# Filler matmuls on the tensor engine in two waits: at the start of the differential-attention pipeline and in the middle of turning the attention output

A Trainium2 kernel in raw Bass, reviewed for correctness before it was run.

## The reference

~~~python
import math
import jax, jax.numpy as jnp
from jax import lax
import numpy as np
D_MODEL = 1024
BATCH = 1
SEQ = 512
DEPTH = 1
DEC_BATCH = 1
DEC_SEQ = 64
PAST_LEN = 256
CHUNK = 64
Q_BLOCK = 128
A_QK_DIM = 64
A_V_DIM = 2 * A_QK_DIM
A_HEADS = D_MODEL // 256
A_WIDTH = A_HEADS * A_V_DIM
B_DIM = 64
B_HEADS = D_MODEL // 128
B_WIDTH = B_HEADS * B_DIM
MIX_WIDTH = A_WIDTH + B_WIDTH
IN_SPLITS = [A_WIDTH, 2 * A_WIDTH, 3 * A_WIDTH, 3 * A_WIDTH + B_WIDTH, 3 * A_WIDTH + 2 * B_WIDTH]
IN_COLS = 3 * A_WIDTH + 3 * B_WIDTH
N_EXPERTS = 64
TOP_K = 6
N_GROUPS = 8
TOPK_GROUPS = 4
EXPERTS_PER_GROUP = N_EXPERTS // N_GROUPS
D_EXPERT = D_MODEL // 4
D_SHARED = D_MODEL // 4
ROUTED_SCALE = 2.5
EPS = 1e-6
NEG_INF = -1e30
kernel_name = "hymba_diffattn_stickbreak_moe_adaln_stream_step"
def rms(x):
    xf = x.astype(jnp.float32)
    y = xf * lax.rsqrt(jnp.mean(xf * xf, axis=-1, keepdims=True) + EPS)
    return y.astype(x.dtype)
def lambda_init_of(layer):
    return 0.8 - 0.6 * math.exp(-0.3 * layer)
def alibi_slopes():
    return jnp.exp2(-8.0 * (jnp.arange(A_HEADS, dtype=jnp.float32) + 1.0) / A_HEADS)
def diff_attention(q, k, v, qpos, kpos, lam):
    s = jnp.einsum('bqhmd,bkhmd->bmhqk', q, k).astype(jnp.float32) * (A_QK_DIM ** -0.5)
    dist = jnp.abs(qpos[:, None] - kpos[None, :]).astype(jnp.float32)
    bias = -alibi_slopes()[:, None, None] * dist
    visible = (kpos[None, :] // CHUNK) <= (qpos[:, None] // CHUNK)
    s = jnp.where(visible, s + bias, NEG_INF)
    p = jax.nn.softmax(s, axis=-1)
    w = p[:, 0] - lam * p[:, 1]
    return jnp.einsum('bhqk,bkhd->bqhd', w.astype(v.dtype), v)
def stick_breaking(q, k, v, qpos, kpos):
    z = jnp.einsum('bqhd,bkhd->bhqk', q, k).astype(jnp.float32) * (B_DIM ** -0.5)
    before = kpos[None, :] < qpos[:, None]
    log_keep = jnp.where(before, jax.nn.log_sigmoid(-z), 0.0)
    rev = lax.cumsum(log_keep, axis=3, reverse=True)
    after = jnp.concatenate([rev[..., 1:], jnp.zeros_like(rev[..., :1])], axis=-1)
    a = jnp.where(before, jnp.exp(jax.nn.log_sigmoid(z) + after), 0.0)
    return jnp.einsum('bhqk,bkhd->bqhd', a.astype(v.dtype), v)
def sweep_queries(fn, q, qpos):
    b, t = q.shape[:2]
    if t % Q_BLOCK != 0 or t <= Q_BLOCK:
        return fn(q, qpos)
    nb = t // Q_BLOCK
    qb = jnp.moveaxis(q.reshape((b, nb, Q_BLOCK) + q.shape[2:]), 1, 0)
    pb = qpos.reshape(nb, Q_BLOCK)
    out = lax.map(lambda blk: fn(blk[0], blk[1]), (qb, pb))
    out = jnp.moveaxis(out, 0, 1)
    return out.reshape((b, t) + out.shape[3:])
def moe_ffn(h, p):
    t = h.shape[0]
    scores = jax.nn.sigmoid((h @ p['w_router']).astype(jnp.float32))
    sel = scores + p['b_router'].astype(jnp.float32)
    group_score = lax.top_k(sel.reshape(t, N_GROUPS, EXPERTS_PER_GROUP), 2)[0].sum(-1)
    _, gidx = lax.top_k(group_score, TOPK_GROUPS)
    gkeep = jnp.any(gidx[..., None] == jnp.arange(N_GROUPS), axis=-2)
    sel = jnp.where(jnp.repeat(gkeep, EXPERTS_PER_GROUP, axis=-1), sel, NEG_INF)
    _, eidx = lax.top_k(sel, TOP_K)
    wts = jnp.take_along_axis(scores, eidx, axis=-1)
    wts = wts / jnp.sum(wts, axis=-1, keepdims=True) * ROUTED_SCALE
    comb = jnp.sum((eidx[..., None] == jnp.arange(N_EXPERTS)) * wts[..., None], axis=-2)
    g = jnp.einsum('td,edf->tef', h, p['w_gate'])
    u = jnp.einsum('td,edf->tef', h, p['w_up'])
    a = jax.nn.silu(g) * u * comb[..., None].astype(h.dtype)
    routed = jnp.einsum('tef,efd->td', a, p['w_down'])
    shared = (jax.nn.silu(h @ p['w_sg']) * (h @ p['w_su'])) @ p['w_sd']
    return routed + shared
def trunk_layer(x, c, past, layer, p):
    b, t, _ = x.shape
    mod = jax.nn.silu(c) @ p['w_ada'] + p['b_ada']
    sh1, sc1, g1, sh2, sc2, g2 = jnp.split(mod, 6, axis=-1)
    h = rms(x) * (1 + sc1[:, None]) + sh1[:, None]
    proj = h @ p['w_in']
    qa, ka, va, qb, kb, vb = jnp.split(proj, IN_SPLITS, axis=-1)
    ka = ka.reshape(b, t, A_HEADS, 2 * A_QK_DIM)
    va = va.reshape(b, t, A_HEADS, A_V_DIM)
    kb = kb.reshape(b, t, B_HEADS, B_DIM)
    vb = vb.reshape(b, t, B_HEADS, B_DIM)
    new_rows = (ka, va, kb, vb)
    if past is None:
        pos0 = 0
        ka_all, va_all, kb_all, vb_all = ka, va, kb, vb
    else:
        pk_a, pv_a, pk_b, pv_b = past
        pos0 = pk_a.shape[1]
        ka_all = jnp.concatenate([pk_a, ka], axis=1)
        va_all = jnp.concatenate([pv_a, va], axis=1)
        kb_all = jnp.concatenate([pk_b, kb], axis=1)
        vb_all = jnp.concatenate([pv_b, vb], axis=1)
    qpos = pos0 + jnp.arange(t, dtype=jnp.int32)
    kpos = jnp.arange(pos0 + t, dtype=jnp.int32)
    lam_init = lambda_init_of(layer)
    lp = p['lam'].astype(jnp.float32)
    lam = jnp.exp(jnp.sum(lp[0] * lp[1])) - jnp.exp(jnp.sum(lp[2] * lp[3])) + lam_init
    qa5 = qa.reshape(b, t, A_HEADS, 2, A_QK_DIM)
    ka5 = ka_all.reshape(b, pos0 + t, A_HEADS, 2, A_QK_DIM)
    oa = sweep_queries(lambda qq, pp: diff_attention(qq, ka5, va_all, pp, kpos, lam), qa5, qpos)
    oa = rms(oa) * p['g_sub_a'] * (1.0 - lam_init)
    qb4 = qb.reshape(b, t, B_HEADS, B_DIM)
    ob = sweep_queries(lambda qq, pp: stick_breaking(qq, kb_all, vb_all, pp, kpos), qb4, qpos)
    ob = rms(ob) * p['g_sub_b']
    o = jnp.concatenate([oa.reshape(b, t, A_WIDTH), ob.reshape(b, t, B_WIDTH)], axis=-1) @ p['w_out']
    x = x + g1[:, None] * o
    h2 = rms(x) * (1 + sc2[:, None]) + sh2[:, None]
    x = x + g2[:, None] * lax.map(lambda hs: moe_ffn(hs, p), h2)
    return x, new_rows
def setup_inputs(seed: int = 0) -> dict:
    key = jax.random.key(seed)
    ks = jax.random.split(key, 26)
    f32 = jnp.float32
    nrm = lambda k, shape, s: jax.random.normal(k, shape, f32) * s
    d = D_MODEL
    return {
        'x_prompt': nrm(ks[0], (BATCH, SEQ, d), 1.0),
        'x_sample': nrm(ks[1], (DEC_BATCH, DEC_SEQ, d), 1.0),
        'cache_a_k': nrm(ks[2], (DEPTH, DEC_BATCH, PAST_LEN, A_HEADS, 2 * A_QK_DIM), 1.0),
        'cache_a_v': nrm(ks[3], (DEPTH, DEC_BATCH, PAST_LEN, A_HEADS, A_V_DIM), 1.0),
        'cache_b_k': nrm(ks[4], (DEPTH, DEC_BATCH, PAST_LEN, B_HEADS, B_DIM), 1.0),
        'cache_b_v': nrm(ks[5], (DEPTH, DEC_BATCH, PAST_LEN, B_HEADS, B_DIM), 1.0),
        'c_prompt': nrm(ks[6], (BATCH, d), 1.0),
        'c_sample': nrm(ks[7], (DEC_BATCH, d), 1.0),
        'w_ada': nrm(ks[8], (DEPTH, d, 6 * d), 0.5 * d ** -0.5),
        'b_ada': nrm(ks[9], (DEPTH, 6 * d), 0.02),
        'w_in': nrm(ks[10], (DEPTH, d, IN_COLS), d ** -0.5),
        'lam_params': nrm(ks[11], (DEPTH, 4, A_QK_DIM), 0.1),
        'g_sub_a': 1.0 + nrm(ks[12], (DEPTH, A_V_DIM), 0.02),
        'g_sub_b': 1.0 + nrm(ks[13], (DEPTH, B_DIM), 0.02),
        'w_out': nrm(ks[14], (DEPTH, MIX_WIDTH, d), MIX_WIDTH ** -0.5),
        'w_router': nrm(ks[15], (DEPTH, d, N_EXPERTS), d ** -0.5),
        'b_router': nrm(ks[16], (DEPTH, N_EXPERTS), 0.01),
        'w_gate': nrm(ks[17], (DEPTH, N_EXPERTS, d, D_EXPERT), d ** -0.5),
        'w_up': nrm(ks[18], (DEPTH, N_EXPERTS, d, D_EXPERT), d ** -0.5),
        'w_down': nrm(ks[19], (DEPTH, N_EXPERTS, D_EXPERT, d), D_EXPERT ** -0.5),
        'w_shared_gate': nrm(ks[20], (DEPTH, d, D_SHARED), d ** -0.5),
        'w_shared_up': nrm(ks[21], (DEPTH, d, D_SHARED), d ** -0.5),
        'w_shared_down': nrm(ks[22], (DEPTH, D_SHARED, d), D_SHARED ** -0.5),
        'g_final': 1.0 + nrm(ks[23], (d,), 0.02),
    }
def reference(x_prompt, x_sample, cache_a_k, cache_a_v, cache_b_k, cache_b_v, c_prompt, c_sample,
              w_ada, b_ada, w_in, lam_params, g_sub_a, g_sub_b, w_out, w_router, b_router,
              w_gate, w_up, w_down, w_shared_gate, w_shared_up, w_shared_down, g_final):
    xp, xs = x_prompt, x_sample
    rows_p, rows_s = [], []
    for l in range(DEPTH):
        p = {'w_ada': w_ada[l], 'b_ada': b_ada[l], 'w_in': w_in[l], 'lam': lam_params[l],
             'g_sub_a': g_sub_a[l], 'g_sub_b': g_sub_b[l], 'w_out': w_out[l],
             'w_router': w_router[l], 'b_router': b_router[l], 'w_gate': w_gate[l],
             'w_up': w_up[l], 'w_down': w_down[l], 'w_sg': w_shared_gate[l],
             'w_su': w_shared_up[l], 'w_sd': w_shared_down[l]}
        xp, rp = trunk_layer(xp, c_prompt, None, l, p)
        xs, rs = trunk_layer(xs, c_sample, (cache_a_k[l], cache_a_v[l], cache_b_k[l], cache_b_v[l]), l, p)
        rows_p.append(rp)
        rows_s.append(rs)
    y_prompt = rms(xp) * g_final
    y_sample = rms(xs) * g_final
    new_a_k_p = jnp.stack([r[0] for r in rows_p])
    new_a_v_p = jnp.stack([r[1] for r in rows_p])
    new_b_k_p = jnp.stack([r[2] for r in rows_p])
    new_b_v_p = jnp.stack([r[3] for r in rows_p])
    new_a_k_s = jnp.stack([r[0] for r in rows_s])
    new_a_v_s = jnp.stack([r[1] for r in rows_s])
    new_b_k_s = jnp.stack([r[2] for r in rows_s])
    new_b_v_s = jnp.stack([r[3] for r in rows_s])
    return (y_prompt, y_sample, new_a_k_p, new_a_v_p, new_b_k_p, new_b_v_p, new_a_k_s, new_a_v_s, new_b_k_s, new_b_v_s)
_drawn_inputs = setup_inputs
def setup_inputs(seed=0):
    import zlib
    import numpy as np
    out = dict(_drawn_inputs(seed))
    spreads = {}
    factors = {'cache_b_k': 3.176, 'g_sub_a': 4.39, 'g_sub_b': 3.524, 'g_final': 2.908}
    for name, (base, spread) in spreads.items():
        noise = np.random.default_rng([zlib.crc32(name.encode()), seed]).standard_normal(out[name].shape)
        drawn = base * np.exp(spread * noise) if base else spread * noise
        out[name] = __import__('jax').numpy.asarray(drawn.astype(out[name].dtype))
    for name, factor in factors.items():
        out[name] = (out[name] * factor).astype(out[name].dtype)
    return out
~~~

## The kernel before

This version passed the check below.

Parts that the change does not touch are left out, as marked.

~~~python
from contextlib import ExitStack
import concourse.bass as bass
from concourse import mybir
F32 = mybir.dt.float32
I32 = mybir.dt.int32
U32 = mybir.dt.uint32
ALU = mybir.AluOpType
ACT = mybir.ActivationFunctionType
AX = mybir.AxisListType.X
P = 128
D = 1024
KC = D // P
TP, TS = 512, 64
T = TP + TS
TH = T // 2
NT = TP // P + 1
ROWS = [P, P, P, P, TS]
PAST = 256
PT = PAST // P
HA, HB = 4, 8
DB = 64
NE, NG, EG = 64, 8, 8
TOPK, TOPG = 6, 4
FE = 256
EPS = 1e-6
BIG = 1e30
LAM0 = 0.8 - 0.6
ADA_FIRST = 4
SLOT = 64
NI = NE + T * TOPK // SLOT
IC = NI + 4
YK = 8
YP = 4
NONE = 1 << 14
def build(nc, x_prompt, x_sample, cache_a_k, cache_a_v, cache_b_k, cache_b_v, c_prompt, c_sample, w_ada, b_ada,
# ... lines 36 to 38 left out
    with ctx:
        sem = lambda name: ctx.enter_context(nc.semaphore(name))
        N_ARENA = 53000
        arena = ctx.enter_context(nc.sbuf_tensor("arena", [P, N_ARENA], F32))
        bank = [ctx.enter_context(nc.psum_tensor(f"bank{i}", [P, 512], F32)) for i in range(8)]
# ... lines 44 to 60 left out
        G_OUT = 6 + 12 - ADA_FIRST
# ... lines 62 to 66 left out
        X = at(a_x, NT, D)
        HT = at(a_h, KC, T)
        OA = at(a_h, NT, D)
        RING = [at(a_ring + 4096 * i, KC, 512) for i in range(3)]
        QT = at(a_att, KC, T)
        OT = QT
        a_kt = a_att + KC * T
        KT = at(a_kt, KC, T)
        a_ckt = a_kt + KC * T
        CKT = at(a_ckt, KC, PAST)
        a_v = a_ckt + KC * PAST
        V = at(a_v, NT, D)
        XN = V
        CV = at(a_v + NT * D, PT, D)
        BIAS = at(a_tmp, HA, 512)
        KO = [at(a_tmp + o, 512) for o in (2048, 2560, 3072, 5632, 6144, 6656)]
        CK = at(a_tmp + 3584, PT, D)
        a_keep = take(1536)
        SE = [at(a_tmp + 3584, 2, 512), at(a_tmp + 4608, 2, 512), at(a_keep, 2, 512)]
        JUNK = SE[2].rearrange("p a b -> p (a b)")
        WT = at(a_tmp + 5632, 2, 512)
        LK = at(a_tmp, 2, 1536)
        LS = [at(a_tmp + 6144 + 384 * i, 3, P) for i in range(2)]
        AT = at(a_tmp + 3072, 2, 1536)
        H2S = at(a_tmp, NT, D)
        SA = at(a_keep, 2, T)
        r_free = (G_OUT + 2) % 3
        r_late = [i for i in range(3) if i != r_free]
        NS = 5
        DN = [at(a_att + 4096 + 2048 * i, 2, D) for i in (3, 0, 1, 2)] + [at(a_tmp + 5120, 2, D)]
        gu_base = [a_ring + 4096 * r_late[0], a_att, a_ring + 4096 * r_late[1], a_ring + 4096 * r_free, a_h]
        GUE = [at(b, 2, KC, FE) for b in gu_base]
        GE = [w[:, 0, :, :] for w in GUE]
        UE = [w[:, 1, :, :] for w in GUE]
        WSG, WSD = RING[r_free], DN[0]
        HG = [at(a_tmp + 512 * i, 512) for i in range(2)]
        YO = [at(a_tmp + 1024 + 512 * i, 512) for i in range(2)]
        HGT = at(a_tmp + 2048, 4, 2, SLOT)
        HGS = at(a_tmp + 2560, 512)
        SI = at(a_tmp + 4224, P)
        AC = at(a_tmp + 4352, P)
        AE = at(a_tmp + 4480, 2, SLOT)
        G1 = at(a_tmp + 5120, 2, D)
        G2 = at(a_tmp + 5120, 2, D)
        GF = at(a_tmp + 3200, D)
        IDENT = at(take(P), P)
        NTRI = at(take(P), P)
        NONES = at(take(P), P)
        UP = at(take(P), P)
        ONES = at(take(P), P)
        SMT = at(take(66), 66)
        ADA_LATER = 12 - ADA_FIRST
        CTS = at(take(KC * (30 + 2 * ADA_LATER)), KC, 30 + 2 * ADA_LATER)
        CT = CTS[:, :, 2 * ADA_LATER - 2:]
        MR = at(take(512), 512)
        SELQ = at(take(2 * ADA_LATER), 2 * ADA_LATER)
        FIRST = 512 * ADA_FIRST
        ADA_AT = [a_att + FIRST * i for i in range(5)] + [a_v + NT * D, a_tmp + FIRST, a_tmp + 2 * FIRST]
        ADA = [at(b, FIRST) for b in ADA_AT]
        MOD = at(take(96), 48, 2)
        WR = at(take(KC * NE), KC, NE)
        BR = at(take(NE), NE)
        SQ = at(a_keep + 1024, 512)
        GA = at(take(2), 2)
        SS = at(take(NT), NT)
        RS = at(take(NT), NT)
        HALF = at(take(60), NT, 12)
        SUMS = at(take(NT * HA * 2), NT, HA, 2)
        MINS = at(take(6), 3, 2)
        CO = at(take(3), 3, 1)
        OS = at(take(60), NT, 12)
        OR = at(take(60), NT, 12)
        LAM = at(take(2), 2)
        NLAM = at(take(1), 1)
        SMALL = at(take(P), P)
        IDX = at(take(2 * IC), 2, IC, dt=U32)
        ICUR = at(take(4), 4, dt=U32)
        START = at(take(NE + 2), NE + 2, dt=I32)
        W6 = at(take(NT * YK), NT, YK)
        LPX = at(a_keep + 1024, 256)
        LPM = at(a_keep + 1280, 128)
# ... lines 148 to 155 left out
        SC = rt(NT, NE)
        SEL = rt(NT, NE)
        G8 = rt(NT * NG, 8)
        GS = rt(NT, 12)
        GTOP = rt(NT, 8)
        GREP = rt(NT, 8)
        GOUT = rt(NT, 12)
        KEEP = rt(NT, NG)
        NEGK = rt(NT, NG)
        SELX = rt(NT, NE + 2)
        ETOP = rt(NT, 8)
        EREP = rt(NT, 8)
        EOUT = rt(NT, NE + 2)
        M = rt(NT, NE)
        LT = at(a_tmp + 6144, 256)
        MS = at(a_tmp + 5120, NT + 1, NE)
        COMB = rt(NT, NE)
        DEN = rt(NT)
        RDEN = rt(NT)
        NB_I = rt(NE, dt=I32)
        NB_J = rt(NE, dt=I32)
        NB = rt(NE)
        ZE = rt(NE)
        INC = rt(NE)
        STF = rt(NE + 2)
        SB = rt(NE)
        SL = rt(NT, NE)
        S8 = rt(NT, 8)
        SIDX = rt(NT, 8, dt=I32)
        COLI = rt(NT, 8, dt=I32)
        PLI = rt(NT, 8, dt=I32)
        COLF = rt(NT, 8)
        PLF = rt(NT, 8)
        RECI = rt(NT, 8, dt=I32)
        RECF = rt(NT, 8)
        ITEMS = rt(IC)
        PLACES = rt(SLOT)
        oh_base = r0[0]
        OHI = [rt(TOPK, IC) for _ in range(2)]
        OHP = [rt(TOPK, SLOT) for _ in range(2)]
        EJ = at(a_tmp + 4736, TOPK, NE)
        DIAG = at(a_tmp + 2048, 2, YP, P)
        YB = [[(0, at(a_ring, TOPK, D))],
# ... lines 199 to 206 left out
        h2_rows = nc.dram_tensor("h2_rows", (T, D), F32, kind="Internal").ap()
        y_rows = nc.dram_tensor("y_rows", (T * YK, D), F32, kind="Internal").ap()
# ... lines 209 to 251 left out
        G_IN = 0
        groups = [[(cols(in_v, n), 0, 512)] for n in range(6)]
        G_ADA = len(groups)
# ... lines 255 to 263 left out
        KEYS = [P, 2 * P, 3 * P, 4 * P, PAST + TS]
        BOFF = [384, 256, 128, 0, 128]
        UNITS = [(i, h) for i in range(NT) for h in range(HA)]
        ZO = [0, 512, 896, 1152]
        ZW = [512, 384, 256, 128]
        ZS = [(0, 512), (512, 384), (896, 384)]
# ... lines 270 to 273 left out
        WOB = [(0, 1), (2, 3), (5, 6), (0, 1)]
        SGB = [(2, 3), (0, 1), (4, 5), (6, 7)]
        SDB = [(0, 1), (2, 3), (4, 5), (6, 7), (0, 0)]
# ... lines 277 to 281 left out
        def _(sp):
# ... lines 283 to 343 left out
            with sp.Fori(0, (NE - NS) // NS - 1) as g:
                for j in range(NS):
                    refill(g * NS + (j + NS), j, True)
            for e in range((NE - NS) // NS * NS, NE - NS):
                refill(e, e % NS, True)
            first = sp.value_load(START[0:1, NE - NS:NE - NS + 1], min_val=1, max_val=NI)
            sp.wait_ge(dn_done, first + 1)
# ... lines 351 to 373 left out
        def _(pool):
# ... lines 375 to 382 left out
            pool.memset(NONES, -1.0)
            pool.memset(ONES, 1.0)
            chain(pool.memset(HALF, -0.5))
            pool.affine_select(out=IDENT, in_=IDENT, compare_op=ALU.not_equal, fill=1.0, base=0, pattern=[[-1, P]], channel_multiplier=1)
            pool.affine_select(out=NTRI, in_=NTRI, compare_op=ALU.is_ge, fill=0.0, base=0, pattern=[[-1, P]], channel_multiplier=1)
            pool.affine_select(out=UP, in_=UP, compare_op=ALU.is_gt, fill=0.0, base=0, pattern=[[1, P]], channel_multiplier=-1)
            pool.iota(BIAS[:, 0, :], pattern=[[-1, 512]], base=384, channel_multiplier=1, allow_small_or_imprecise_dtypes=True).then_inc(pool_c, 1)
            pool.wait_ge(ms_ready, 1)
            pool.tensor_tensor(RS, SS, HALF[:, 0, 0:NT], ALU.pow).then_inc(rs_ready, 1)
# ... lines 392 to 418 left out
                pool.wait_ge(lk_ready, 3 * h + 2)
                pool.wait_ge(ls_ready, 2 * h + 1)
                pool.tensor_tensor(ls[:, 1, :], lk[:, ZO[1] + P:ZO[1] + 2 * P], lk[:, ZO[2]:ZO[2] + P], ALU.add)
                pool.tensor_tensor(ls[:, 2, :], lk[:, ZO[1] + 2 * P:ZO[1] + 3 * P], ls[:, 0, :], ALU.add).then_inc(ls_ready, 1)
            def masks(h):
                for s in range(3):
                    pool.wait_ge(eb_done, 3 * h + s + 1)
                    if h < HB:
                        blocks = [ZO[j] for j in ([2, 3], [1], [0])[s]]
                        for o in blocks:
                            v = AT[:, h % 2, o:o + P]
                            last = pool.affine_select(out=v, in_=v, compare_op=ALU.is_gt, fill=0.0, base=0, pattern=[[1, P]], channel_multiplier=-1)
                        last.then_inc(at_ready, 1)
                    elif s == 0:
                        v = AT[0:TS, h % 2, 1024:1536].rearrange("p (h q) -> p h q", q=TS)
                        pool.affine_select(out=v, in_=v, compare_op=ALU.is_gt, fill=0.0, base=0, pattern=[[0, HB], [1, TS]], channel_multiplier=-1).then_inc(at_ready, 1)
            for p in range(HB // 2):
                later_logs(2 * p)
                later_logs(2 * p + 1)
                masks(2 * p)
                masks(2 * p + 1)
                if p == 0:
                    pool.wait_ge(osa_ready, 1)
                    pool.tensor_tensor(OR[:, :, 0:HA], OS[:, :, 0:HA], HALF[:, :, 0:HA], ALU.pow).then_inc(ora_ready, 1)
                else:
                    b_rms(2 * p - 2)
                    b_rms(2 * p - 1)
            b_rms(HB - 2)
            b_rms(HB - 1)
            masks(HB)
            b_rms(HB)
            for t in range(NT):
                pool.wait_ge(ms_ready, 2 + t)
                pool.tensor_tensor(RS[:, t:t + 1], SS[:, t:t + 1], HALF[:, 0, 0:1], ALU.pow).then_inc(rs_ready, 1)
            pool.wait_ge(tr_done, 27)
            pool.wait_ge(logit_done, 1)
            pool.iota(RECI, pattern=[[2 * P * YK, NT], [2, 8]], base=-NONE, channel_multiplier=2 * YK)
            pool.iota(ITEMS, pattern=[[1, IC]], base=0, channel_multiplier=0, allow_small_or_imprecise_dtypes=True)
            chain(pool.iota(PLACES, pattern=[[1, SLOT]], base=0, channel_multiplier=0, allow_small_or_imprecise_dtypes=True))
            pool.tensor_copy(RECF, RECI).then_inc(rec_ready, 1)
            pool.wait_ge(sidx_ready, 1)
            for t in (0, 2):
                if t:
                    pool.wait_ge(oh_done, TOPK * (t - 1))
                for k in range(TOPK):
                    pool.tensor_scalar(OHI[0][:, k, :], ITEMS, COLF[:, t, k:k + 1], None, ALU.is_equal).then_inc(ohi_ready, 1)
            pool.wait_ge(h2_stored, 16 * NT)
            pool.memset(HG[0], 0.0)
            chain(pool.memset(HG[1], 0.0))
            pool.wait_ge(idx_ready, 1)
            pairs = pool.value_load(START[0:1, NE + 1:NE + 2], min_val=1, max_val=NI // 2)
            h2_halves = h2_rows.rearrange("t (h d) -> (t h) d", h=2)
            y_halves = y_rows.rearrange("t (h d) -> (t h) d", h=2)
            def gather(i, x, column):
                pool.tensor_copy(ICUR[:, x:x + 1], column).then_inc(cur_tok, 1)
                pool.wait_ge(cur_tok, i + 1)
                pool.sem_inc(pool_mark)
                pool.indirect_dma_start(HG[x], None, h2_halves, bass.IndirectOffsetOnAxis(ap=ICUR[:, x:x + 1], axis=0),
                                        bounds_check=2 * T - 1, oob_is_err=False).then_inc(gathered[x], 16)
            def scatter(i, x):
                pool.tensor_copy(ICUR[:, 2 + x:3 + x], IDX[:, 1, bass.ds(i, 1)]).then_inc(cur_row, 1)
                pool.wait_ge(cur_row, i + 1)
                pool.sem_inc(pool_mark)
                pool.indirect_dma_start(y_halves, bass.IndirectOffsetOnAxis(ap=ICUR[:, 2 + x:3 + x], axis=0), YO[x], None,
                                        bounds_check=2 * T * YK - 1, oob_is_err=False).then_inc(scattered[x], 16)
            gather(0, 0, IDX[:, 0, 1:2])
            gather(1, 1, IDX[:, 0, 2:3])
            pool.wait_ge(yo_ready, 1)
            for x in range(2):
                pool.indirect_dma_start(y_halves, bass.IndirectOffsetOnAxis(ap=IDX[:, 1, 0:1], axis=0), YO[x], None,
                                        bounds_check=2 * T * YK - 1, oob_is_err=False).then_inc(scattered[x], 16)
            pool.wait_ge(hg_staged, 1)
            gather(2, 0, IDX[:, 0, 3:4])
            with pool.Fori(0, pairs) as g:
                for x in range(2):
                    i = g * 2 + x
                    pool.wait_ge(hg_staged, i + 2)
                    pool.sem_inc(pool_mark)
                    gather(i + 3, 1 - x, IDX[:, 0, bass.ds(i + 4, 1)])
                    pool.wait_ge(yo_ready, i + 2)
                    pool.sem_inc(pool_mark)
                    scatter(i, x)
            pool.wait_ge(yo_ready, pairs * 2 + 2)
            pool.sem_inc(pool_mark)
            scatter(pairs * 2, 0)
            pool.wait_ge(gathered[0], (pairs + 2) * 16)
            pool.wait_ge(gathered[1], (pairs + 1) * 16)
            for t in range(NT):
                pool.wait_ge(fin_ms, t + 1)
                pool.tensor_tensor(RS[:, t:t + 1], SS[:, t:t + 1], HALF[:, 0, 0:1], ALU.pow).then_inc(fin_rs, 1)
            pool.wait_ge(new_stored, 64)
            for b, c in enumerate((2, 2, 2, 2, 1, 1)):
                pool.wait_ge(ko_stored[b], 16 * c)
        @block.tensor
        def _(pe):
            def back(src, r, b):
                for k in range(KC):
                    last = pe.transpose(bank[b + k // 4][0:r, (k % 4) * P:(k % 4 + 1) * P], src(k), IDENT)
                return last
            def turn_chunk(src, k):
                for t in range(4):
                    last = pe.transpose(bank[k % 4][:, t * P:t * P + P], src[:, t, k * P:k * P + P], IDENT)
                last.then_inc(tr_done, 1)
            def turn(src, r, half=None, sample=None, begun=0, only_prompt=False):
                for k in range(begun, KC):
                    if k == 4 and half:
                        pe.wait_ge(*half)
                    if k >= 4:
                        pe.wait_ge(tr_act if k % 2 else tr_dve, (4 if k % 2 else 5) * r + (k - 4) // 2 + 1)
                    turn_chunk(src, k)
                if not only_prompt:
                    turn_sample(src, sample)
            def turn_sample(src, sample=None, odd_apart=False):
                if sample:
                    pe.wait_ge(*sample)
                for k in range(KC):
                    b = bank[7] if odd_apart and k % 2 else bank[4]
                    last = pe.transpose(b[:, k * TS:k * TS + TS], src[0:TS, 4, k * P:k * P + P], IDENT[0:TS, 0:TS])
                last.then_inc(tr_done, 1)
            def turned(r):
                pe.wait_ge(tr_dve, 5 * (r + 1))
                pe.wait_ge(tr_act, 4 * (r + 1))
            def turned_sample():
                pe.wait_ge(tr_dve, 15)
                pe.wait_ge(tr_act, 13)
            def ada(a, g):
                n = a - ADA_FIRST
                pe.wait_ge(ring_ld[g % 3], ring_count(g))
                for k in range(KC):
                    q = k % 4
                    place = CTS[:, k, 2 * (ADA_LATER - 1 - n):2 * (ADA_LATER - 1 - n) + 32]
                    last = pe.matmul(bank[6][32 * q:32 * q + 32, :], place, RING[g % 3][:, k, :], start=(n == 0 and k < 4),
                                     stop=(n == ADA_LATER - 1 and k >= 4), skip_group_check=True, tile_position=(0, 32 * q))
                last.then_inc(ada_done, 1)
            def ada_first(k):
                pe.wait_ge(ada_ld[k], 16)
                for q in range(ADA_FIRST):
                    last = pe.matmul(bank[6][32 * q:32 * q + 32, :], CT[:, k, :], ADA[k][:, 512 * q:512 * q + 512], start=(k == 0), stop=(k == KC - 1),
                                     tile_position=(0, 32 * q))
                if k == KC - 1:
                    last.then_inc(ada_done, ADA_FIRST)
            def keep_warm(n):
                pe.matmul(bank[5][:, 0:n], ONES, BIAS[:, 1, 0:n], start=True, stop=True)
            def ada_turn_first():
                pe.wait_ge(mr_ready, ADA_FIRST)
                for m in range(4):
                    last = pe.matmul(bank[6][:, 0:32].rearrange("p (q m s) -> p q m s", m=4, s=2)[:, :, m, :], MR[:, m * P:m * P + P],
                                     IDENT.rearrange("p (q s) -> p q s", s=32)[:, :, 0:2], start=True, stop=True)
                last.then_inc(mod_mm, ADA_FIRST)
            def ada_turn_later():
                pe.wait_ge(mr_ready, 12)
                for m in range(4):
                    last = pe.matmul(bank[6][:, 0:8 * ADA_LATER].rearrange("p (g m s) -> p g m s", m=4, s=2)[:, :, m, :], MR[:, m * P:m * P + P],
                                     SELQ.rearrange("p (g s) -> p g s", s=2), start=True, stop=True)
                last.then_inc(mod_mm, ADA_LATER)
            def wide(w, src, m, a, b, chunk=None):
                for k in range(KC):
                    if chunk:
                        chunk(k)
                    lw = w[:, k, m * P:m * P + P]
                    pe.matmul(bank[a][:, 0:TH], lw, src[:, k, 0:TH], start=(k == 0), stop=(k == KC - 1))
                    last = pe.matmul(bank[b][:, 0:TH], lw, src[:, k, TH:T], start=(k == 0), stop=(k == KC - 1))
                return last
            pe.wait_ge(pool_c, 1)
            pe.wait_ge(small_ld, 96)
            pe.transpose(bank[7][:, 0:66], SMALL[0:66, :], IDENT[0:66, 0:66]).then_inc(small_t, 1)
            pe.wait_ge(c_ready, 1)
            for k in range(4):
                ada_first(k)
            pe.wait_ge(xn_ready, NT)
            for k in range(4):
                turn_chunk(XN, k)
            ada_first(4)
            ada_first(5)
            turn(XN, 0, begun=4)
            pe.wait_ge(lam_neg, 1)
            pe.wait_ge(smt_ready, 1)
            pe.matmul(bank[7][:, 0:1], ONES[0:1, :], LAM[0:1, 0:1], start=True, stop=True).then_inc(lam_bc, 1)
            ada_first(6)
            ada_first(7)
            keep_warm(256)
            ada_turn_first()
            keep_warm(512)
            turned(0)
            def keys_back(a, t):
                if t == 0:
                    pe.wait_ge(proj_dve if a == 0 else proj_act, 5 if a == 0 else 15)
                q = NT * a + t
                if q >= 2:
                    pe.wait_ge(kb_evac, q - 1)
                else:
                    pe.wait_ge(nlam_ready, 1)
                b = bank[5 + 2 * (q % 2)]
                r = ROWS[t]
                for m in range(4):
                    last = pe.transpose(b[0:r, m * P:m * P + P], KT[:, 4 * a + m, t * P:t * P + r], IDENT)
                last.then_inc(kb_done, 1)
            def ready(k):
                pe.wait_ge(in0_ld[k // 2], 16)
                pe.wait_ge(ht_act if k % 2 else ht_dve, k // 2 + 1)
            for n in range(6):
                g = G_IN + n
                if g:
                    pe.wait_ge(ring_ld[g % 3], ring_count(g))
                w = RING[g % 3]
                before, base = (proj_dve if n % 2 == 0 else proj_act), 5 * ((n - 1) // 2)
                own, own_base = (proj_act if n % 2 == 0 else proj_dve), 5 * (n // 2)
                for t in range(NT if n % 3 == 2 else 4):
                    if n % 3 < 2:
                        if t >= 2:
                            pe.wait_ge(own, own_base + t - 1)
                        elif n == 3:
                            pe.wait_ge(before, base + 2 * t + 2)
                        elif n:
                            pe.wait_ge(before, base + (3 if t == 0 else 5))
                        wide(w, HT, t, 2 * (t % 2), 2 * (t % 2) + 1, ready if n == t == 0 else None).then_inc(proj_done, 2 if t == 3 else 1)
                    else:
                        pe.wait_ge(before, base + (3 if t < 2 else 5))
                        r = ROWS[t]
                        for k in range(KC):
                            if t < 4:
                                last = pe.matmul(bank[t][:, :], HT[:, k, t * P:t * P + P], w[:, k, :], start=(k == 0), stop=(k == KC - 1))
                            else:
                                for x in range(2):
                                    last = pe.matmul(bank[4][x * TS:x * TS + TS, 0:256], HT[:, k, TP:T], w[:, k, 256 * x:256 * x + 256],
                                                     start=(k == 0), stop=(k == KC - 1))
                        last.then_inc(proj_done, 1)
                        if t:
                            keys_back(n // 3, t - 1)
                if n % 3 == 2:
                    keys_back(n // 3, NT - 1)
            pe.wait_ge(ck_ld, 32)
            for j in range(PT):
                for a in range(2):
                    q = 2 * NT + 2 * j + a
                    pe.wait_ge(kb_evac, q - 1)
                    b = bank[5 + 2 * (q % 2)]
                    for m in range(4):
                        last = pe.transpose(b[:, m * P:m * P + P], CK[:, j, 512 * a + m * P:512 * a + m * P + P], IDENT)
                    last.then_inc(kb_done, 1)
            def a_scores(u):
                i, h = UNITS[u]
                r = ROWS[i]
                if u == 0:
                    pe.wait_ge(proj_dve, 15)
                    pe.wait_ge(proj_act, 15)
                if u >= 2:
                    pe.wait_ge(sa_read, 2 * (u - 1))
                if i == 4 and h == 0:
                    pe.wait_ge(kb_evac, 14)
                for m in range(2):
                    b = bank[2 * (u % 2) + m]
                    q = QT[m * DB:m * DB + DB, h, i * P:i * P + r]
                    if i < 4:
                        last = pe.matmul(b[:, 0:KEYS[i]], q, KT[m * DB:m * DB + DB, h, 0:KEYS[i]], start=True, stop=True)
                    else:
                        pe.matmul(b[0:r, 0:PAST], q, CKT[m * DB:m * DB + DB, h, :], start=True, stop=True)
                        last = pe.matmul(b[0:r, PAST:PAST + TS], q, KT[m * DB:m * DB + DB, h, TP:T], start=True, stop=True)
                last.then_inc(sa_done, 1)
            def a_turn(u):
                i, h = UNITS[u]
                r = ROWS[i]
                if u >= 2:
                    pe.wait_ge(wta_evac, u - 1)
                else:
                    pe.wait_ge(kb_evac, 14)
                pe.wait_ge(wa_ready, u + 1)
                for j in range((KEYS[i] + P - 1) // P):
                    w = min(P, KEYS[i] - j * P)
                    last = pe.transpose(bank[4 + u % 2][0:w, j * P:j * P + r], SE[u % 3][0:r, 1, j * P:j * P + w], IDENT[0:r, 0:r])
                last.then_inc(wta_done, 1)
            def a_values(u):
                i, h = UNITS[u]
                r = ROWS[i]
                nj = (KEYS[i] + P - 1) // P
                if u >= 2:
                    pe.wait_ge(oa_evac, u - 1)
                pe.wait_ge(wta_evac, u + 1)
                for j in range(nj):
                    w = min(P, KEYS[i] - j * P)
                    v = V[:, j, h * P:h * P + P] if i < 4 else (CV[:, j, h * P:h * P + P] if j < PT else V[0:TS, 4, h * P:h * P + P])
                    last = pe.matmul(bank[6 + u % 2][0:r, 0:P], WT[0:w, u % 2, j * P:j * P + r], v, start=(j == 0), stop=(j == nj - 1))
                last.then_inc(pva_done, 1)
            pe.wait_ge(cv_ld, 32)
            for u in range(len(UNITS) + 3):
                if u < len(UNITS):
                    a_scores(u)
                if 2 <= u <= len(UNITS) + 1:
                    a_turn(u - 2)
                if u >= 3:
                    a_values(u - 3)
            def b_scores(h):
                if h == 0:
                    pe.wait_ge(oa_evac, len(UNITS))
                else:
                    pe.wait_ge(eb_done, 3 * (h if h < HB else HB - 1))
                for j in ((2, 3, 1, 0) if h < HB else (2, 1, 0)):
                    if h < HB:
                        for g in (h, h + 1):
                            o = g % 2 * DB
                            last = pe.matmul(zbank(g, j), KT[o:o + DB, 4 + h // 2, j * P:j * P + P], QT[o:o + DB, 4 + h // 2, j * P:TP],
                                             start=(j < 3), stop=True, skip_group_check=True)
                            if j != 2:
                                last.then_inc(z_done, 1)
                    else:
                        r = P if j < PT else TS
                        for x, g in enumerate((0, 2, 4, 6, 1, 3, 5, 7)):
                            o = g % 2 * DB
                            if x == 4:
                                last.then_inc(z_half, 1)
                                pe.wait_ge(z_half, 3 - j)
                            k = CKT[o:o + DB, 4 + g // 2, j * P:j * P + P] if j < PT else KT[o:o + DB, 4 + g // 2, TP:T]
                            last = pe.matmul(bank[3 * (h % 2) + j][0:r, g * TS:g * TS + TS], k, QT[o:o + DB, 4 + g // 2, TP:T],
                                             start=(g == 0), stop=True, skip_group_check=True)
                        last.then_inc(z_done, 1)
            def b_sums(h):
                for j in ((3, 2, 1, 0) if h < HB else (2, 1, 0)):
                    s = min(j, 2)
                    pe.wait_ge(lk_ready, 3 * h + 3 - s)
                    if h < HB:
                        out = zbank(h, j)
                        last = pe.matmul(out, NTRI, LK[:, h % 2, ZO[j]:ZO[j] + ZW[j]], start=False, stop=True, skip_group_check=True)
                        if j < 3:
                            last = pe.matmul(out[:, P:2 * P], NONES, LK[:, h % 2, ZO[j + 1]:ZO[j + 1] + P], start=False, stop=True, skip_group_check=True)
                        if j < 2:
                            pe.wait_ge(ls_ready, 2 * h + 2 - j)
                            later = LS[h % 2][:, 0, :] if j == 1 else LS[h % 2][:, 1:3, :].rearrange("p a b -> p (a b)")
                            last = pe.matmul(out[:, 2 * P:ZW[j]], NONES, later, start=False, stop=True, skip_group_check=True)
                        if j != 3:
                            last.then_inc(p_done, 1)
                    else:
                        r = P if j < PT else TS
                        out = bank[3 * (h % 2) + j][0:r, :]
                        last = pe.matmul(out, NTRI[0:r, 0:r], LK[0:r, h % 2, j * 512:j * 512 + 512], start=False, stop=True, skip_group_check=True)
                        for l in range(j + 1, 3):
                            rl = P if l < PT else TS
                            last = pe.matmul(out, NONES[0:rl, 0:r], LK[0:rl, h % 2, l * 512:l * 512 + 512], start=False, stop=True, skip_group_check=True)
                        last.then_inc(p_done, 1)
            def b_values(h):
                if h >= 1:
                    pe.wait_ge(ob_evac, h)
                pe.wait_ge(at_ready, 3 * h + 3 if h < HB else 3 * HB + 1)
                if h < HB:
                    for i in range(4):
                        for j in range(i + 1):
                            o = ZO[j] + (i - j) * P
                            last = pe.matmul(bank[7][:, i * DB:i * DB + DB], AT[:, h % 2, o:o + P], V[:, j, 512 + h * DB:512 + h * DB + DB],
                                             start=(j == 0), stop=(j == i))
                else:
                    pe.wait_ge(eb_done, 3 * HB + 3)
                    for g in range(HB):
                        c = slice(512 + g * DB, 512 + g * DB + DB)
                        for j in range(3):
                            r = P if j < PT else TS
                            v = CV[:, j, c] if j < PT else V[0:TS, 4, c]
                            last = pe.matmul(bank[7][0:TS, g * DB:g * DB + DB], AT[0:r, h % 2, j * 512 + g * TS:j * 512 + g * TS + TS], v,
                                             start=(j == 0), stop=(j == 2))
                last.then_inc(pvb_done, 1)
            for p in range(HB // 2):
                b_scores(2 * p)
                if p:
                    b_values(2 * p - 1)
                ada(ADA_FIRST + 2 * p, G_ADA + 2 * p)
                ada(ADA_FIRST + 2 * p + 1, G_ADA + 2 * p + 1)
                b_sums(2 * p)
                b_sums(2 * p + 1)
                if p < HB // 2 - 1:
                    b_values(2 * p)
            b_scores(HB)
            b_values(HB - 2)
            ada_turn_later()
            b_values(HB - 1)
            b_sums(HB)
            b_values(HB)
            def on_rows(first, s, a, b):
                for k in range(KC):
                    last = pe.matmul(bank[(a, b)[k // 4]][:, (k % 4) * P:(k % 4 + 1) * P], MOD[:, first + k, s:s + 1].to_broadcast([P, P]), IDENT, start=True, stop=True)
                return last
            pe.wait_ge(eb_done, 3 * (HB + 1))
            pe.wait_ge(on_ready, NT)
            turn(OA, 1, half=(on_ready, NT + HB), sample=(on_ready, NT + HB + 1))
            pe.wait_ge(mod_ready, 12)
            on_rows(16, 0, 5, 6).then_inc(g1_mm, 1)
            turned(1)
            on_rows(16, 1, 7, 4).then_inc(g1_mm, 1)
            for n in range(2):
                pe.wait_ge(ring_ld[(G_OUT + n) % 3], ring_count(G_OUT + n))
            w = [RING[(G_OUT + n) % 3] for n in range(2)]
            for t in range(4):
                if t == 2:
                    pe.wait_ge(g1_ready, 1)
                if t == 3:
                    pe.wait_ge(x1_ready, 1)
                for n in range(2):
# ... lines 813 to 820 left out
            pe.wait_ge(xn_ready, NT + 4)
            turn(XN, 2, only_prompt=True)
            pe.wait_ge(router_ld, 32)
            for x, k in enumerate((0, 1, 2, 3, 5, 7, 4, 6)):
# ... lines 825 to 827 left out
            last.then_inc(lt_done, 1)
            turn_sample(XN, (xn_ready, 2 * NT), odd_apart=True)
            pe.wait_ge(lt_evac, 1)
            for j in range(2):
# ... lines 832 to 850 left out
            pe.wait_ge(h2_evac, NT)
            pe.matmul(bank[6][:, 0:NT * NE], UP, M.rearrange("p t e -> p (t e)"), start=True, stop=False)
            pe.matmul(bank[6][:, 0:NT * NE], ONES, MS[:, 0:NT, :].rearrange("p t e -> p (t e)"), start=False, stop=True)
            pe.matmul(bank[7][:, 0:NE], ONES, MS[:, NT, :], start=True, stop=True).then_inc(pos_done, 1)
            shared_in(1)
            for u in range(NT * TOPK):
# ... lines 857 to 1581 left out
_INS = ["x_prompt", "x_sample", "cache_a_k", "cache_a_v", "cache_b_k", "cache_b_v", "c_prompt", "c_sample", "w_ada", "b_ada",
        "w_in", "lam_params", "g_sub_a", "g_sub_b", "w_out", "w_router", "b_router", "w_gate", "w_up", "w_down",
        "w_shared_gate", "w_shared_up", "w_shared_down", "g_final"]
_OUTS = [(1, TP, D), (1, TS, D), (1, 1, TP, HA, P), (1, 1, TP, HA, P), (1, 1, TP, HB, DB), (1, 1, TP, HB, DB),
         (1, 1, TS, HA, P), (1, 1, TS, HA, P), (1, 1, TS, HB, DB), (1, 1, TS, HB, DB)]
def kernel(**inputs):
# ... lines 1588 to 1592 left out
    for name in _INS:
        a = np.ascontiguousarray(inputs[name])
        arrays[f"in_{name}"] = a
        args.append(nc.dram_tensor(f"in_{name}", a.shape, F32, kind="ExternalInput").ap())
    for i, shape in enumerate(_OUTS):
        args.append(nc.dram_tensor(f"out_{i}", shape, F32, kind="ExternalOutput").ap())
# ... lines 1599 to 1602 left out
~~~

## The change

The tensor engine sits idle while the first softmax units are computed, and again while the later half of the normalised attention output is being finished. The change adds a helper, `unread(b)`, that multiplies `ONES` by `V[:, 0, 0:512]` into a PSUM bank whose result nobody uses. Three such matmuls run before the first `a_turn` and two before the `half` wait in `turn`, so that the array stays busy and its clock stays up. Later real matmuls overwrite these banks with `start=True`.

~~~diff
--- before.py
+++ after.py
@@ -521,8 +521,10 @@
                 last.then_inc(tr_done, 1)
             def turn(src, r, half=None, sample=None, begun=0, only_prompt=False):
                 for k in range(begun, KC):
                     if k == 4 and half:
+                        unread(5)
+                        unread(6)
                         pe.wait_ge(*half)
                     if k >= 4:
                         pe.wait_ge(tr_act if k % 2 else tr_dve, (4 if k % 2 else 5) * r + (k - 4) // 2 + 1)
                     turn_chunk(src, k)
@@ -655,8 +657,10 @@
                     b = bank[5 + 2 * (q % 2)]
                     for m in range(4):
                         last = pe.transpose(b[:, m * P:m * P + P], CK[:, j, 512 * a + m * P:512 * a + m * P + P], IDENT)
                     last.then_inc(kb_done, 1)
+            def unread(b):
+                pe.matmul(bank[b][:, :], ONES, V[:, 0, 0:512], start=True, stop=True)
             def a_scores(u):
                 i, h = UNITS[u]
                 r = ROWS[i]
                 if u == 0:
@@ -702,8 +706,11 @@
             pe.wait_ge(cv_ld, 32)
             for u in range(len(UNITS) + 3):
                 if u < len(UNITS):
                     a_scores(u)
+                if u == 2:
+                    for b in (6, 7, 6):
+                        unread(b)
                 if 2 <= u <= len(UNITS) + 1:
                     a_turn(u - 2)
                 if u >= 3:
                     a_values(u - 3)
~~~

## The check

The check is the build for the chip, then a run in the instruction-level simulator with its race detector on. The run must end, and the outputs must be finite and agree with the reference within bounds. The ways it can end:

A. it passes
B. a data race: two accesses to the same memory (SBUF, PSUM or DRAM) that nothing orders, a PSUM bank conflict among them
C. a semaphore race: a wait that different increments can meet, or an increment or clear that is not ordered with a wait and can change what the wait sees
D. deadlock or hang: instructions wait on each other for ever, whether the build finds the cycle, the simulator stops, or the run times out
E. NaN or inf turns up in an output or on the way
F. wrong values: finite, but they differ from the reference by more than the check allows
G. a read of memory that was never written or still holds another tile's data, or an access out of bounds
H. the build refuses the kernel: no space, an operand or instruction that the hardware rules do not allow, or a check of the builder such as low-precision accumulation
I. the chip stops the program with an error

## The review, before the run

The fillers add no semaphore increments or waits, so every existing count is unchanged. What can break is their operands and the four bank placements.

**Operands, safe.**
- `ONES` is set once, before `pool_c`.
- `V[:, 0, 0:512]` comes from projection group n=2. `a_scores(0)` waits `proj_dve` 15 and `proj_act` 15 before the first filler.
- In `turn(OA, 1, ...)` the V bytes are still V. `XN` aliases them, but its second writing follows the output projection, which is later on PE.
- `DN[0]` spans a_att+10240 to 12288 and so covers `V[:, 0, :]` (a_att+11264 to 12288). It also covers `XN[:, 0, :]`, so its load must already wait until `turn(XN, 2)` has run.

**Build, safe.** The shape is 128x128 by 128x512 fp32 into one full bank. `unread` is defined before the only `turn` call with `half` set.

**Written bits, safe.** `a_values`, `ada` (n == 0, k < 4), `b_values` and `on_rows` all reopen their regions with `start=True`.

**Bank 6 at u == 2, safe.** Its earlier contents were the first modulation columns. HT is built from `MOD`, and `ready(k)` waits for HT, so that read is over.

**Bank 5 in `turn`, safe.** The scores of odd heads appear to live there. `pe.wait_ge(eb_done, 3 * (HB + 1))` covers the last exponentials.

**Bank 7 at u == 2, the least trusted place.**
- Key turning uses `bank[5 + 2 * (q % 2)]` for q = 0 to 13, so q = 13 leaves its result in bank 7.
- Before issuing q = 13, PE waits only for `kb_evac` 12, which covers evacuations q = 0 to 11.
- The wait for `kb_evac` 14 stands inside `a_turn` for u < 2. The fillers run before `a_turn(0)`. The other such wait, in `a_scores`, fires only at i == 4, h == 0, which is u = 16.
- Between q = 13 and `unread(7)`, PE passes `cv_ld`, `proj_dve`/`proj_act` 15 and `sa_read` 2 from `a_scores(2)`. The projection counts concern other banks.
- placeholder Score reads need a PSUM-plus-`BIAS` operation, so they are most likely on the vector engine.
- V for n = 5 is evacuated by the vector engine (`own` is `proj_dve`), so the scalar engine is the natural one for the keys turned alongside it. One shared `kb_evac` counter favours keeping that engine through q = 13.
- In that case no edge orders the read of bank 7 before the filler write. The old code was covered, since bank 7 was first written by `a_values(1)`.

The Trainium skill's PSUM page says that a TensorE write and another engine's read of one bank and quadrant must be kept apart by a semaphore. The hardware does not arbitrate them.

**Bank 6 in `turn`, second doubt.**
- `ada_turn_later` writes `bank[6][:, 0:64]`, which another engine reads into `MOD`. PE learns that this read is over at `pe.wait_ge(mod_ready, 12)`.
- That wait comes after `turn(OA, 1, ...)`, just before `on_rows(16, 0, 5, 6)`. `unread(6)` now runs ahead of it.
- Its cover is indirect: `b_sums(HB)` waits `lk_ready` up to 27. This suffices if the vector engine reads `bank[6]` for `MOD` before it raises those counts. If that read comes later and nothing else orders it, the filler races with it and could spoil the modulation.

**Numerics.** If both orders hold indirectly, no output changes, because no filler result is consumed. If the bank 7 order is missing, the detector should object before values matter.

A safe form would wait for `kb_evac` 14 before the first fillers and `mod_ready` 12 before `unread(6)`.

Chances: A 34%, B 58%, C 2%, D 1%, E 1%, F 2%, G 1%, H 1%, I 0%.

Forecast: B

## The result

The version failed with a data race.

~~~text
PsumBankConflict: PSUM bank conflict (core 0): PE WRITE(bank7) and the earlier Activation READ(bank7) both use PSUM bank 7, partitions 0-31, and nothing orders them: the earlier instruction is Activation instruction #55 and engine PE is only synchronized with Activation instructions through #53. Two engines may not access one 2048-byte PSUM bank within the same 32-partition quadrant at the same time, reads included and whether or not their bytes overlap (here partitions 0-127 on Activation and 0-127 on PE): the bank is one single-ported RAM per partition and the hardware does not arbitrate. On trn2 the NEFF runs to completion and NRT reports TRAINIUM_NC_ERROR_TYPE_PSUM_COLLISION (NRT_EXEC_COMPLETED_WITH_ERR, code 1004), a colliding read can return corrupted data and a colliding Activation or DVE write is mostly dropped; measured for every pairing of a PE write, an Activation read or write and a DVE read or write in one block, clean across quadrants and across banks. Order the two with a semaphore wait, or put them on different banks. (neuron-cc's scheduler fences such pairs, in a pass concourse does not run; Tile serializes the accesses to each PSUM bank.)
Prior Instruction I-3829 : ACT TensorCopy wait:S[kb_done]>=14 out=[dt.float32@arena_set+32896:[[53000, 128], [256, 4], [1, 128]]] in=[dt.float32@bank7_set:[[512, 128], [1, 512]]]  update:S[kb_evac]++1
Current Instruction I-1583 :  PE Matmult out=[dt.float32@bank7_set:[[512, 128], [1, 512]]] in=[dt.float32@arena_set+33792:[[53000, 128], [1, 512]], dt.float32@arena_set+50176:[[53000, 128], [1, 128]]] start_tensor_calc=True stop_tensor_calc=True tile_size=(128, 128) tile_position=(0, 0) 
~~~

## The repair

A later version passed the same check. Against the failing version:

~~~diff
--- before.py
+++ after.py
@@ -702,19 +702,19 @@
                     w = min(P, KEYS[i] - j * P)
                     v = V[:, j, h * P:h * P + P] if i < 4 else (CV[:, j, h * P:h * P + P] if j < PT else V[0:TS, 4, h * P:h * P + P])
                     last = pe.matmul(bank[6 + u % 2][0:r, 0:P], WT[0:w, u % 2, j * P:j * P + r], v, start=(j == 0), stop=(j == nj - 1))
                 last.then_inc(pva_done, 1)
             pe.wait_ge(cv_ld, 32)
             for u in range(len(UNITS) + 3):
                 if u < len(UNITS):
                     a_scores(u)
                 if u == 2:
-                    for b in (6, 7, 6):
+                    for b in (6, 6, 6):
                         unread(b)
                 if 2 <= u <= len(UNITS) + 1:
                     a_turn(u - 2)
                 if u >= 3:
                     a_values(u - 3)
             def b_scores(h):
                 if h == 0:
                     pe.wait_ge(oa_evac, len(UNITS))
                 else:
~~~

## Why

The fault is the middle trip of the first filler loop, `for b in (6, 7, 6):` with `unread(b)`. It writes all of bank 7 while the last evacuation of the key turning may still be reading that bank.

**Who reads bank 7.** Key turning uses `b = bank[5 + 2 * (q % 2)]`. The cache part has `q = 2 * NT + 2 * j + a`, so its last step, j = 1 and a = 1, is q = 13 and lands in bank 7.

The tool's prior instruction is that evacuation. It waits for `S[kb_done]>=14`, the count after q = 0 to 13, reads 512 columns of `bank7_set` and raises `kb_evac`.

Its output address confirms this. The filler's `V[:, 0, 0:512]` sits at 33792, so CKT starts 2048 earlier, at 31744. Row 4, column 128 of CKT is 31744 + 4 × 256 + 128 = 32896, the address printed.

**What PE knows by then.** In code order PE does the following:
1. For q = 13 it waits `pe.wait_ge(kb_evac, q - 1)`, that is 12, which covers q = 0 to 11 only. It then transposes into bank 7.
2. It waits `cv_ld` 32.
3. In `a_scores(0)` it waits `proj_dve` 15 and `proj_act` 15, which belong to the projections.
4. In `a_scores(2)` it waits `sa_read` 2.
5. In the u == 2 trip it issues `unread(6)`, `unread(7)`, `unread(6)`.
6. Only then does `a_turn(0)` wait `pe.wait_ge(kb_evac, 14)`.

None of waits 2 to 4 orders Activation's copy of q = 13 before the filler. The tool says so: the copy is Activation instruction #55, and PE is synchronized only through #53. The `PE Matmult` reported writes all of bank 7 from V and `ONES`, and `unread(7)` is issued nowhere else.

Before the change the same order was safe. The first attention write to bank 7 was `a_values(1)`, on `bank[6 + u % 2]`, two loop trips after `a_turn(0)` had waited for 14.

**The repair.** One line changes: `(6, 7, 6)` becomes `(6, 6, 6)`. Key turning uses banks 5 and 7 only. Bank 6 last held the first modulation columns, and their reader is finished before HT is complete, which `ready(k)` waits for. The next user, `a_values(0)`, is on the same engine and opens with `start=True`.

This is a cure: the conflicting access is gone. The three fillers keep their number and size.

The other fillers, `unread(5)` and `unread(6)` in `turn`, and the `unread` helper itself are unchanged in the passing version. The two fillers in `turn` have no part in the failure.

Waiting `kb_evac` 14 before the fillers should also work; not run.

**Not settled.** What Activation #54 is cannot be read from the message. One reading is that #53 to #55 are the copies for q = 11, 12 and 13. The engine that raises `sa_read` is in lines left out; its wait evidently does not carry an order to #55. The order that makes `unread(6)` in `turn` safe ahead of `mod_ready` 12 also lies in lines left out.

## On a chip

Yes, if the two accesses overlap: the Trainium skill's page "PSUM — Partial Sum Buffer" says a TensorE write against a ScalarE read of one bank and quadrant is not arbitrated, ends the run with status 1004 and can hand the reader wrong data. From the code, that data would be the cached keys in `CKT[:, 4:8, 128:256]`, and a filler that landed before the copy would replace them altogether. How often the timing would allow either on a chip is not shown.

## The review in hindsight

The forecast of B was right, and the place named as least trusted is the one the tool reports. The deciding step was counting q to 13, seeing that PE had waited only for `kb_evac` 12, and noticing that the wait for 14 stands inside `a_turn`, after the fillers.

The review could not see the evacuating engine and inferred Activation from the alternation of `proj_act` and `proj_dve`. The tool confirms that engine. The review stated the inference as one, and the chance of 34% for a pass reflects it.

The second doubt, `unread(6)` ahead of `mod_ready` 12, did not turn out to be a fault: the later version keeps that line and passes. The proposed `mod_ready` 12 wait before it was therefore not needed for this check.

## What to carry to other kernels

A matmul whose result nobody uses is still a write to a PSUM bank, and it needs the same order against that bank's last reader as a real one. When work is moved or added ahead of an existing wait, list what that wait was protecting and check whether the new instruction needs it too. In a two-bank rotation guarded as this one is, the wait before step q covers only the reads up to step q − 2, so both banks may still be being read when the loop ends. Before placing a filler in a bank, check that the bank's last reader is already ordered before it and that the bank holds no result or open accumulation that is still needed.
